# A change to a kernel

A Trainium2 kernel in raw Bass for eight cores. Each change is traced through the code before it is run; then its result is given, and at the end why.

## The inputs

From the reference program:

~~~python
D_MODEL = 1024
BATCH = 16
SEQ = 2048
DEPTH = 1
HEAD_DIM = 64
HEADS_PER_GROUP = 4
DILATION_GROUPS = ((128, 1), (512, 4), (2048, 16))
N_ATT_GROUPS = len(DILATION_GROUPS)
N_ATT_HEADS = N_ATT_GROUPS * HEADS_PER_GROUP
ATT_WIDTH = N_ATT_HEADS * HEAD_DIM
ATT_OUT_WIDTH = HEADS_PER_GROUP * HEAD_DIM
BLOCK = 128
POOL_WINDOWS = (2, 4, 8, 16)
N_POOL_GROUPS = len(POOL_WINDOWS)
POOL_WIDTH = D_MODEL
POOL_GROUP_WIDTH = POOL_WIDTH // N_POOL_GROUPS
IN_WIDTH = 3 * ATT_WIDTH + POOL_WIDTH + 2 * D_MODEL
D_FF = -(-8 * D_MODEL // (3 * 256)) * 256
N_ADA = 6
DEEPNORM_ALPHA = (2.0 * DEPTH) ** 0.25
DEEPNORM_BETA = (8.0 * DEPTH) ** -0.25
LN_EPS = 1e-5
kernel_name = "hybrid_dilated_attn_pool_deepnorm_adaln"
def setup_inputs(seed: int = 0) -> dict:
    key = jax.random.key(seed)
    ks = jax.random.split(key, 20)
    f32 = jnp.float32
    nrm = lambda k, shape, s: jax.random.normal(k, shape, f32) * s
    w_in = nrm(ks[3], (DEPTH, D_MODEL, IN_WIDTH), D_MODEL ** -0.5)
    w_in = w_in.at[:, :, 2 * ATT_WIDTH:3 * ATT_WIDTH].multiply(DEEPNORM_BETA)
    return {
        "x": nrm(ks[0], (BATCH, SEQ, D_MODEL), 1.0),
        "c": nrm(ks[1], (BATCH, D_MODEL), 1.0),
        "w_ada": nrm(ks[2], (DEPTH, D_MODEL, N_ADA * D_MODEL), 0.5 * D_MODEL ** -0.5),
        "b_ada": nrm(ks[4], (DEPTH, N_ADA * D_MODEL), 0.02),
        "w_in": w_in,
        "w_branch_att": nrm(ks[5], (DEPTH, ATT_OUT_WIDTH, D_MODEL), ATT_OUT_WIDTH ** -0.5),
        "w_pool_group": nrm(ks[6], (DEPTH, N_POOL_GROUPS, POOL_GROUP_WIDTH, POOL_GROUP_WIDTH), POOL_GROUP_WIDTH ** -0.5),
        "pool_scale": 1.0 + nrm(ks[7], (DEPTH, POOL_WIDTH), 0.1),
        "w_branch_pool": nrm(ks[8], (DEPTH, POOL_WIDTH, D_MODEL), POOL_WIDTH ** -0.5),
        "w_out": nrm(ks[9], (DEPTH, D_MODEL, D_MODEL), DEEPNORM_BETA * D_MODEL ** -0.5),
        "ln1_g": 1.0 + nrm(ks[10], (DEPTH, D_MODEL), 0.02),
        "ln1_b": nrm(ks[11], (DEPTH, D_MODEL), 0.02),
        "w_gate": nrm(ks[12], (DEPTH, D_MODEL, D_FF), D_MODEL ** -0.5),
        "w_up": nrm(ks[13], (DEPTH, D_MODEL, D_FF), D_MODEL ** -0.5),
        "w_down": nrm(ks[14], (DEPTH, D_FF, D_MODEL), DEEPNORM_BETA * D_FF ** -0.5),
        "ln2_g": 1.0 + nrm(ks[15], (DEPTH, D_MODEL), 0.02),
        "ln2_b": nrm(ks[16], (DEPTH, D_MODEL), 0.02),
    }
~~~

## The kernel

This version passes the check below. Parts that the changes do not touch are left out, as marked.

~~~python
import contextlib
import math
from collections import namedtuple
import numpy as np
import concourse.bass as bass
import concourse.mybir as mybir
from concourse.ap import AP
from concourse.bass_utils import run_bass_kernel_spmd
F32 = mybir.dt.float32
BF16 = mybir.dt.bfloat16
ALU = mybir.AluOpType
AF = mybir.ActivationFunctionType
# ... lines 13 to 15 left out
S = 2048
# ... lines 17 to 25 left out
POOL_W = (2, 4, 8, 16)
NW = 6
# ... lines 28 to 40 left out
def const_tables():
# ... lines 42 to 44 left out
    diff = np.where(c < 128, c - k, 128 + (c - 128) - k)
# ... lines 46 to 69 left out
        for _ in range(per):
# ... lines 71 to 73 left out
def spread(fill, n):
    out = []
    done = 0
    for i in range(n):
        upto = (len(fill) * (i + 1) + n - 1) // n
        out.append(fill[done:upto])
        done = upto
    return out
class WorkOrder:
# ... lines 83 to 137 left out
    def qk_units(self, b, ph):
        return [[("qk", b, ph, tt, mc)] for tt in range(4) for mc in range(2)]
    def v_units(self, b, g):
        return [[("v", b, g, pr)] for pr in range(8)]
# ... lines 142 to 147 stand in the diff
    def sequence(self, b, fills):
        if b == 0:
            self.put([("xtile", 0)])
            for i in range(2):
                self.put([("mod", 4 + i), ("mod", i), ("scale1", i)])
            self.put([("xtile", tt) for tt in range(1, 4)] + [("consts1",)])
            for i in range(2, 4):
                self.put([("mod", 4 + i), ("mod", i), ("scale1", i)])
                self.put([("hmod", 0, m) for m in range(4 * (i - 2), 4 * (i - 1))])
            qk, vv = self.qk_units(b, 0), self.v_units(b, 0)
            for tt in range(4):
                for i in range(2):
                    self.put(qk[2 * tt + i])
# ... lines 161 to 166 left out
        mods = [[("mod", it)] for it in range(8, 24)] if b == 0 else []
        folds = [[("foldget",)], [("foldprep",)]] + [[("fold", m2, q)] for m2 in range(4) for q in range(4)]
# ... lines 169 to 184 left out
                merged.append(f)
                merged += extra[len(extra) * i // 8:len(extra) * (i + 1) // 8]
            dealt += spread(merged, 4)
        pj, bd = zip(*[self.pool_units(b, 0, g) for g in range(4)])
# ... lines 189 to 195 stand in the diff
                tail[3 + i].append(mul[0][i])
        if b > 0:
            for i in range(2):
                late = spread(fills[4 * i:4 * i + 4] if i == 0 else fills[4:], len(dealt[i]))
                dealt[i] = [f for j, f_ in enumerate(dealt[i]) for f in [f_] + late[j]]
        self.attention(b, dealt + tail)
        if b == 0:
            self.put([("scale2",)])
        self.run(bd[3], [inv[1][0], mul[0][3], inv[1][1], mul[1][0], mul[1][1]], 2)
        fills = [inv[1][2], inv[1][3], mul[1][2], mul[1][3]]
# ... lines 206 to 215 stand in the diff
            fill = list(fills[t])
            if t >= 2:
                po, so = divmod(t - 2, 4)
                self.put([("pv", b, po, 2 * so), ("pv", b, po, 2 * so + 1)])
# ... lines 220 to 226 left out
            if t < 24:
                ph, sp = divmod(t, 4)
                for pr in (2 * sp, 2 * sp + 1):
                    self.put([("sc", b, ph, pr)])
# ... lines 231 to 260 left out
    def norm2_units(self, b, hf, part, c0, w, si, lead=1):
# ... lines 262 to 264 left out
        for m in range(KC + 1):
            one = []
# ... lines 267 to 286 left out
    def half(self, b, hf, fills):
# ... lines 288 to 290 left out
        if hf == 1:
            pj, bd = zip(*[self.pool_units(b, 1, g) for g in range(4)])
# ... lines 293 to 386 left out
class Counts:
    def __init__(self, steps):
        self.steps = steps
        self.value = {}
        self.taker = {}
        self.before = {}
        self.bank = {}
# ... lines 394 to 400 left out
        self.total = {}
# ... lines 402 to 405 left out
    def up_by(self, flag, step, n=1):
        self.total[flag] = self.total.get(flag, 0) + n
        self.value[flag, step] = self.total[flag]
    def count_flags(self):
# ... lines 410 to 412 left out
        for s in self.steps:
            k = s[0]
            if k == "feed" and cast_by_pool(s):
                self.up_by("cast", s)
            if k == "hmod":
# ... lines 418 to 423 stand in the diff
                self.up_by(k, s, 2)
            elif k == "scale2":
                self.up_by("scale2", s, 6)
            elif k == "mom":
                self.before[s] = cen.get(s[2], 0)
                self.up_by("mean", s)
                self.up_by("msq", s)
            elif k == "rstd":
                self.before[s] = scl.get(s[2], 0)
                self.up_by("lnvar", s)
                self.up_by("rstd", s)
            elif k == "cen":
                self.up_by("cen", s)
                cen[s[5]] = self.value["cen", s]
            elif k == "scl":
                self.up_by("scl", s)
                scl[s[5]] = self.value["scl", s]
            elif k == "out":
                self.up_by("out", s)
                self.up_by(("do", n_out % 8), s, 16)
                self.out_flag[s] = n_out % 8
                n_out += 1
            elif k == "up":
# ... lines 447 to 449 left out
                self.gate_before[s] = (ups[-5], 1) if same else (("close", s[1], s[2], KC - 1, 1), 0)
            if k == "pp" and s[2] == 0 and s[4] == 3:
                self.up_by("uh", s)
            if (k == "qk" and s[2] == 0) or (k == "v" and s[2] == 0) or k == "pp" or (k == "band" and (s[2] == 1 or s[3] < 2)):
                swap ^= 1
                self.taker[s] = "act" if swap else "dve"
            elif k in ("qk", "v"):
                self.taker[s] = "act"
            elif k == "band":
                self.taker[s] = "dve"
            elif k == "pv":
                self.taker[s] = "act" if s[2] < 2 and s[3] % 2 == 0 else "dve"
# ... lines 462 to 468 stand in the diff
        at = 0
        def fill(name, takings, hold=False):
            nonlocal at
# ... lines 472 to 476 left out
            filled[bk] += 1
            free = taken[bk]
            taken[bk] += takings
            self.bank[name] = Turn(bk, filled[bk], free, extra[bk], taken[bk])
# ... lines 481 to 487 left out
        for s in self.steps:
# ... lines 489 to 521 left out
            elif k in one and (s, 0) not in self.bank:
                for j in range(one[k]):
                    fill((s, j), 1)
        self.banks_filled = filled
    def done(self, step):
# ... lines 527 to 531 left out
    def weights(s):
        k = s[0]
        if k == "mod":
            return [("ada", s[1])]
        if k == "qk":
            return [("qk", s[1], s[2])]
        if k == "v":
# ... lines 539 to 546 stand in the diff
            return [(n, s[1], s[2], s[3] // 2) for n in ("ga", "gb", "fo")]
        if k == "wo":
            return [("wo", s[1], s[2], s[4] // 2)]
        if k == "up" and not (s[1] == NB - 1 and s[2] == 1 and s[3] == len(FGROUPS) - 1):
# ... lines 551 to 558 left out
    def count_loads(self):
# ... lines 560 to 570 left out
        free, landed, held_by = list(range(NW)), [0] * NW, [None] * NW
        self.slot_after = {}
        nxt = 0
        def issue(place):
            nonlocal nxt
            while free and nxt < len(wanted):
                sl, w = free.pop(0), wanted[nxt]
# ... lines 578 to 592 left out
    def wait_ge(self, flag, value):
        if value > self.passed.get(flag.name, 0):
            self.engine.wait_ge(flag, value)
            self.passed[flag.name] = value
class Chip:
# ... lines 598 to 634 left out
    def memory(self):
# ... lines 636 to 638 left out
        self.corr_t = sb("corr_t", [P, 4, 16], F32)
        self.onesm = sb("onesm", [P, P], BF16)
        self.ones_t = sb("ones_t", [P, 64], BF16)
        self.cT_t = sb("cT_t", [P, KC, NB], F32)
# ... lines 643 to 663 left out
        self.t12_t = sb("t12_t", [P, 4, 512], F32)
# ... lines 665 to 669 left out
        self.ybs_f = self.part(self.ybs_t[:].bitcast(F32), 1536, 0, [[512, 3], [1, 512]])
        self.psum = [self.es.enter_context(self.nc.psum_tensor(f"ps{i}", [P, 512], F32)) for i in range(8)]
    def flags(self):
        f = self.flag
        self.full = [f(f"bank_full{i}") for i in range(8)]
        self.taken = [f(f"bank_taken{i}") for i in range(8)]
# ... lines 676 to 684 left out
        self.c1_landed = f("const_landed")
        self.c2_landed = f("bands_landed")
        self.c3_landed = f("later_bias_landed")
        self.cond_ready = f("cond_ready")
# ... lines 689 to 692 left out
        self.h_dve = f("h_by_dve")
        self.exp_ready = f("exp_ready")
        self.keysum_ready = f("key_blocks_summed")
        self.rden_ready = f("rden_ready")
# ... lines 697 to 702 stand in the diff
        self.cast_ready = f("cast_ready")
        self.square_ready = f("square_ready")
        self.pair_ready = f("pair_ready")
        self.stat_seen = f("stat_seen")
# ... lines 707 to 715 left out
    def part(self, t, width, off, dims, p0=0, n=P):
        return AP(t.tensor, t.offset + p0 * width + off, [[width, n]] + [list(d) for d in dims])
    def t1(self, off, dims):
        return self.part(self.T1[:], 8192, off, dims)
    def t2(self, off, dims, p0=0, n=P):
        return self.part(self.T2[:], 8192, off, dims, p0, n)
    def t3(self, off, dims):
        return self.part(self.T3[:], 8192, off, dims)
    def t3f(self, off, dims):
        return self.part(self.T3f, 4096, off, dims)
    def t4(self, off, dims):
        return self.part(self.T4[:], 4096, off, dims)
    def t4b(self, off, dims):
        return self.part(self.T4b, 8192, off, dims)
    def sg(self, off, n):
# ... lines 731 to 736 stand in the diff
        return self.t1(m * 1024 + c0, [[1, w]])
    def h2(self, kk, tt):
        return self.t2(kk * 1024 + tt * 512, [[1, 512]])
# ... lines 740 to 749 left out
    def keysum(self, e, pr, j, n):
        return self.part(self.t12b, 4096, e * 1024 + (pr % 4) * 256 + j * 128, [[1, 128 * n]])
# ... lines 752 to 755 left out
    def stat_wide(self, buf):
        if buf < 3:
            return self.ybs_f[:, buf, :]
# ... lines 759 to 781 left out
def tensor_engine(nc, m, c, steps):
# ... lines 783 to 789 left out
    def landed(w):
        pe.wait_ge(m.w_landed[c.load[w].slot], c.load[w].landed)
        return c.load[w].slot
    def in_sbuf(name):
        t = c.bank[name]
        pe.wait_ge(m.taken[t.bank], t.taken)
# ... lines 796 to 801 left out
    def product(out, pairs):
        for i, (lhsT, rhs) in enumerate(pairs):
            ins = nc.tensor.matmul(out, lhsT, rhs, start=(i == 0), stop=(i == len(pairs) - 1))
        return ins
    for s in steps:
        k = s[0]
        if k == "mod":
            pe.wait_ge(m.cond_ready, 1)
            sl = landed(("ada", s[1]))
            t = opened((s, 0))
            for mc in range(2):
                ins = product(m.psum[t.bank][:, mc * 2:mc * 2 + 2],
                              [(m.w(sl, kk, mc * 128, 128), m.scT_t[:, kk, :]) for kk in range(KC)])
            ins.then_inc(m.full[t.bank], 1)
        elif k == "qk":
            _, b, ph, tt, mc = s
            sl = landed(("qk", b, ph))
            t = opened((s, 0))
            for kk in range(KC):
# ... lines 821 to 824 left out
                ins = nc.tensor.matmul(m.psum[t.bank][:, :], m.w(sl, kk, mc * 128, 128),
                                       m.hT[:, kk, tt * 512:tt * 512 + 512], start=(kk == 0), stop=(kk == KC - 1))
            ins.then_inc(m.full[t.bank], 1)
        elif k == "v":
            _, b, g, pr = s
            sl = landed(("v", b, g))
            h_ready(b, pr // 2 if g == 0 else 3)
            t = opened((s, 0))
            for j in range(2):
                ts = tok_slice(g, 2 * pr + j)
                ins = product(m.psum[t.bank][:, j * 256:j * 256 + 256],
                              [(m.hT[:, kk, ts], m.w(sl, kk, 0, 256)) for kk in range(KC)])
            ins.then_inc(m.full[t.bank], 1)
        elif k == "sc":
# ... lines 839 to 845 left out
            for j in range(2):
                for e in range(2):
                    gb = 2 * pr + j
                    ins = nc.tensor.matmul(
# ... lines 850 to 852 left out
                    if j == 1:
                        ins.then_inc(m.full[ts[e].bank], 1)
        elif k == "pv":
# ... lines 856 to 866 left out
            for j in range(2):
# ... lines 868 to 876 left out
                for e in range(2):
                    every = m.keysum(e, pr, j, 1) if len(keys) > 1 else m.probs(e, pr, j * 256, [[1, 128]])
                    ins = nc.tensor.matmul(m.ps(t.bank, 256 + j * 128, [[1, 128]], 64 * e, 64), m.ones_t[:], every,
                                           start=True, stop=True)
            ins.then_inc(m.full[t.bank], 1)
        elif k == "fold":
            _, m2, q = s
            pe.wait_ge(m.pg_ready, 1)
            sl = landed(("bp", m2))
            t = opened((s, 0))
            for j in range(2):
                g, cc = q, j
                ins = product(m.psum[t.bank][:, j * 256:j * 256 + 256],
                              [(m.pool_map(ec, g, cc * 128, 128), m.w(sl, 2 * g + ec, 0, 256)) for ec in range(2)])
            ins.then_inc(m.full[t.bank], 1)
        elif k == "pp":
            _, b, hf, g, gi = s
            sl = landed(("pi", b, hf, g))
            h_ready(b, 2 * hf + gi // 2)
            t = opened((s, 0))
            for j in range(2):
                tk = hf * HALF + 128 * (2 * gi + j)
# ... lines 899 to 907 stand in the diff
            product(m.psum[t.bank][:, :], [(m.w(sl, kk, cc * 128, 128), m.hT[:, kk, t0:t0 + 512])
                                           for kk in range(KC)]).then_inc(m.full[t.bank], 1)
        elif k == "band":
            _, b, hf, g, cc, tq = s
            pe.wait_ge(m.c2_landed, 32)
            for gi in range(2 * tq + 2):
                in_sbuf((("pp", b, hf, g, gi), 0))
            if hf == 1:
                pe.wait_ge(m.uh_ready, c.value["uh", ("pp", b, 0, g, 3)])
            t = opened((s, 0))
            for i in range(4):
                tau = 1 + 4 * tq + i
                opening = hf == 0 and tau == 1
                ins = nc.tensor.matmul(
                    m.psum[t.bank][:, i * 128:i * 128 + 128], m.u_t[:, g % 2, tau, cc * 128:cc * 128 + 128],
                    m.bands_t[:, g * 3 + (2 if opening else 0), :], start=True, stop=opening)
                if not opening:
                    src = m.uh_t[:, g, cc * 128:cc * 128 + 128] if tau == 1 else m.u_t[:, g % 2, tau - 1, cc * 128:cc * 128 + 128]
                    ins = nc.tensor.matmul(m.psum[t.bank][:, i * 128:i * 128 + 16], src,
                                           m.bands_t[:, g * 3 + 1, 0:16], start=False, stop=True)
            ins.then_inc(m.full[t.bank], 1)
        elif k == "gate":
            _, b, hf, mo, tt = s
            sa, sb = landed(("ga", b, hf, mo // 2)), landed(("gb", b, hf, mo // 2))
# ... lines 932 to 934 left out
            for j, sl in enumerate((sa, sb)):
                t = opened((s, j))
                product(m.psum[t.bank][:, :], [(m.w(sl, kk, fo, 128), m.hT[:, kk, t0:t0 + 512])
# ... lines 938 to 942 left out
            product(m.psum[t.bank][:, :], [(m.watt[:, kc, mo * 128:mo * 128 + 128], m.attT[:, kc, t0:t0 + 512])
                                           for kc in range(2)]).then_inc(m.full[t.bank], 1)
        elif k == "close":
            _, b, hf, mo, tt = s
# ... lines 947 to 953 stand in the diff
            product(m.psum[t.bank][:, :], [(m.w(sl, kk, (mo % 2) * 128, 128), m.h2(kk, tt))
                                           for kk in range(KC)]).then_inc(m.full[t.bank], 1)
        elif k == "wo":
            _, b, hf, tt, mo = s
            sl = landed(("wo", b, hf, mo // 2))
            pe.wait_ge(m.merged_ready, c.value["close", ("close", b, hf, KC - 1, tt)])
            t = opened((s, 0))
            product(m.psum[t.bank][:, :], [(m.w(sl, kk, (mo % 2) * 128, 128), m.t3(kk * 1024 + tt * 512, [[1, 512]]))
                                           for kk in range(KC)]).then_inc(m.full[t.bank], 1)
        elif k == "stat":
            for fed, halved, first, last in s[1]:
# ... lines 965 to 972 left out
                if first:
                    for j in range(len(ts)):
                        opened((key, j))
                for j in range(2):
# ... lines 977 to 980 left out
                    ins = nc.tensor.matmul(out, lh, m.stat_buf(buf, j, w), start=first, stop=last)
                    if last and not (halved and j == 0):
                        ins.then_inc(m.full[t.bank], 1)
            if not last:
                ins.then_inc(m.stat_seen, 1)
        elif k == "upk":
            _, b, hf, tt, kk = s
            for fl in range(3):
                for j, n in enumerate(("wg", "wu")):
                    sl = landed((n, b, hf, fl // 2))
# ... lines 991 to 995 left out
        elif k == "upend":
            _, b, hf, tt = s
            pe.wait_ge(m.h2_ready, c.value["h2", ("h2", b, hf, KC - 1, tt)])
            for fl in range(3):
                for j, n in enumerate(("wg", "wu")):
                    sl = c.load[n, b, hf, fl // 2].slot
                    t = c.bank[("up", b, hf, 0, fl, tt), j]
                    for kk in (KC - 2, KC - 1):
                        ins = nc.tensor.matmul(m.psum[t.bank][:, :], m.w(sl, kk, (fl % 2) * 128, 128), m.h2(kk, tt),
                                               start=False, stop=(kk == KC - 1))
                    ins.then_inc(m.full[t.bank], 1)
        elif k == "up" and not is_block(s):
# ... lines 1008 to 1010 left out
            for j, n in enumerate(("wg", "wu")):
# ... lines 1012 to 1015 left out
                else:
                    sl = landed((n, b, hf, f // 2))
# ... lines 1018 to 1020 left out
        elif k in ("down", "downa"):
# ... lines 1022 to 1025 left out
            sl = landed(("wd", b, hf, fg, mo // 2))
            t = c.bank[name, 0] if k == "down" and split else opened((name, 0))
            for kf in range(split) if k == "downa" else range(split, nf):
# ... lines 1029 to 1032 left out
                ins = nc.tensor.matmul(m.psum[t.bank][:, 0:w], m.w(sl, kf, (mo % 2) * 128, 128), m.act(kf, c0, w),
                                       start=(kf == 0), stop=(kf == nf - 1))
            if k == "down":
                ins.then_inc(m.full[t.bank], 1)
def scalar_engine(nc, m, c, steps):
    act = Lane(nc.scalar)
    def filled(name):
        t = c.bank[name]
        act.wait_ge(m.full[t.bank], t.full)
        return t
# ... lines 1043 to 1051 left out
    nc.scalar.activation(m.scT_t[:], m.cT_t[:], AF.Silu).then_inc(m.cond_ready, 1)
    for s in steps:
# ... lines 1054 to 1060 left out
        elif k == "expset":
            act.wait_ge(m.ones_ready, 3)
            act.wait_ge(m.cond_ready, 1)
            nc.scalar.activation(m.cT_t[:, 0, 0:1], m.eps_t[:], AF.Exp)
        elif k == "qk" and c.taker[s] == "act":
# ... lines 1066 to 1069 left out
            else:
                nc.scalar.copy(dst, src).then_inc(m.taken[t.bank], 1)
        elif k == "v" and c.taker[s] == "act":
            t = filled((s, 0))
            nc.scalar.copy(m.t3(s[3] * 512, [[1, 512]]), m.psum[t.bank][:, :]).then_inc(m.taken[t.bank], 1)
        elif k == "ex":
# ... lines 1076 to 1080 left out
            for j0, nj, w in ([(0, 2, ws[0])] if ws[0] == ws[1] else [(0, 1, ws[0]), (1, 1, ws[1])]):
                ins = nc.scalar.activation(m.probs(e, pr, j0 * 256, [[256, nj], [1, w]]),
                                           m.t4(to + j0 * 256, [[256, nj], [1, w]]), AF.Exp)
            ins.then_inc(m.exp_ready, 1)
# ... lines 1085 to 1109 left out
        elif k == "pp":
            _, b, hf, g, gi = s
            t = c.bank[s, 0]
            if c.taker[s] == "act":
                filled((s, 0))
                act.wait_ge(m.fold_landed[g % 2], 32)
                nc.scalar.copy(m.u_t[:, g % 2, 1 + 2 * gi:3 + 2 * gi, :],
                               m.psum[t.bank][:, :].rearrange("p (a c) -> p a c", c=256)).then_inc(m.taken[t.bank], 1)
            if hf == 0 and gi == 3:
                act.wait_ge(m.taken[t.bank], t.taken)
                nc.scalar.copy(m.uh_t[:, g, :], m.u_t[:, g % 2, 8, :]).then_inc(m.uh_ready, 1)
        elif k == "pq":
            _, b, hf, cc, tq = s
# ... lines 1123 to 1127 left out
            t = filled((s, 0))
            if hf == 0 and tq == 1:
                if b > 0:
                    act.wait_ge(m.diff_ready, c.value["diff", ("diff", b - 1, 1, cc, 0)])
# ... lines 1132 to 1137 stand in the diff
            nc.scalar.activation(m.t2((2 * g + cc) * 1024 + tq * 512, [[1, 512]]), m.psum[t.bank][:, :], AF.Copy,
                                 scale=1.0 / POOL_W[g]).then_inc(m.taken[t.bank], 1)
# ... lines 1140 to 1146 stand in the diff
            elif b + hf > 0:
                t = c.bank[last_up(b, hf), 1]
                act.wait_ge(m.taken[t.bank], t.taken)
            t = filled((s, 0))
            nc.scalar.activation(m.sg_t[:, si, :], m.psum[t.bank][:, :], AF.Sigmoid).then_inc(m.taken[t.bank], 1)
            if mo > 0:
                t = c.bank[("close", b, hf, mo - 1, tt), 0]
                act.wait_ge(m.taken[t.bank], t.taken)
            t = filled((s, 1))
            nc.scalar.activation(m.sg_t[:, si + 1, :], m.psum[t.bank][:, :], AF.Sigmoid).then_inc(m.taken[t.bank], 1)
        elif k == "feed":
# ... lines 1158 to 1161 left out
            if not cast_by_pool(s):
                nc.scalar.copy(m.stat_buf(buf, 0, w), m.y(mo, c0, w))
# ... lines 1164 to 1170 left out
        elif k == "mom":
# ... lines 1172 to 1175 left out
            if (key, 1) in c.bank:
                filled((key, 1))
                t = filled((key, 0))
                nc.scalar.copy(m.st_t[:, mean, 0:w], m.psum[t.bank][:, 0:w]).then_inc(m.mean_ready, 1)
                nc.scalar.activation(m.st_t[:, 0, 0:w], m.psum[t.bank][:, 0:w], AF.Square).then_inc(m.msq_ready, 1)
            else:
# ... lines 1182 to 1184 left out
                nc.scalar.copy(m.st_t[64:128, mean, :], m.psum[t.bank][0:64, :]).then_inc(m.mean_ready, 1)
# ... lines 1186 to 1208 left out
        elif k == "x1":
            _, b, hf, mo, tt = s
            act.wait_ge(m.c1_landed, 64)
# ... lines 1212 to 1220 left out
        elif k == "lnset":
            act.wait_ge(m.ones_ready, 3)
            act.wait_ge(m.cond_ready, 1)
# ... lines 1224 to 1230 left out
def vector_engine(nc, m, c, steps):
    dve = Lane(nc.vector)
    def filled(name):
        t = c.bank[name]
        dve.wait_ge(m.full[t.bank], t.full)
        return t
    def in_sbuf(name):
        t = c.bank[name]
        dve.wait_ge(m.taken[t.bank], t.taken)
# ... lines 1240 to 1242 left out
    for s in steps:
        k = s[0]
        if k == "mod":
# ... lines 1246 to 1248 left out
            nc.vector.tensor_tensor(
                m.modT[:, j0:j0 + 2, :], m.psum[t.bank][:, 0:4].rearrange("p (j b) -> p j b", b=NB),
                m.badaT_t[:, j0:j0 + 2].unsqueeze(2).broadcast_to([P, 2, NB]), ALU.add).then_inc(m.taken[t.bank], 1)
        elif k == "scale1":
# ... lines 1253 to 1255 left out
            nc.vector.tensor_scalar(m.A1[:, 2 * i:2 * i + 2, :], m.modT[:, 8 + 2 * i:10 + 2 * i, :], 1.0, None,
                                    ALU.add).then_inc(m.scale1_ready, 1)
        elif k == "hmod" and s[2] % 2 == 1:
# ... lines 1259 to 1261 left out
            nc.vector.tensor_scalar(m.hT[:, mo, tt * 512:tt * 512 + 512], m.x_stage(tt, mo), m.A1[:, mo, 0:1],
                                    m.modT[:, mo, 0:1], ALU.mult, ALU.add).then_inc(m.h_dve, 1)
        elif k == "hcv":
# ... lines 1265 to 1268 left out
            nc.vector.tensor_scalar(m.hT[:, mo, tt * 512:tt * 512 + 512], m.t3f(q * 2048 + tt * 512, [[1, 512]]),
                                    m.A1[:, mo, b:b + 1], m.modT[:, mo, b:b + 1], ALU.mult, ALU.add).then_inc(m.h_dve, 1)
        elif k == "qk" and c.taker[s] == "dve":
            t = filled((s, 0))
            src, dst = qk_places(m, s, t.bank)
            if s[4] == 0:
                nc.vector.tensor_scalar(dst, src, 0.125, None, ALU.mult).then_inc(m.taken[t.bank], 1)
# ... lines 1276 to 1280 left out
        elif k == "sc":
# ... lines 1282 to 1284 left out
            dve.wait_ge(m.c1_landed, 64)
            if g > 0:
                dve.wait_ge(m.c3_landed, 16)
            for e in range(2):
# ... lines 1289 to 1294 left out
                for j0, nj, w in ([(0, 2, ws[0])] if ws[0] == ws[1] else [(0, 1, ws[0]), (1, 1, ws[1])]):
                    ins = nc.vector.tensor_tensor(
                        m.t4(to + j0 * 256, [[256, nj], [1, w]]), m.ps(t.bank, j0 * 256, [[256, nj], [1, w]]),
                        m.bias_t[:, h:h + 1, 0:w].broadcast_to([P, nj, w]), ALU.add)
                ins.then_inc(m.taken[t.bank], 1)
        elif k == "pv" and c.taker[s] == "dve":
# ... lines 1301 to 1320 left out
            nc.vector.tensor_tensor(dst, src, dst, ALU.add).then_inc(m.taken[t.bank], 1)
        elif k == "att":
            _, b, hp, q = s
            dve.wait_ge(m.rden_ready, c.value["rden", ("rden", b, hp, q)])
            in_sbuf((("pv", b, 4 + hp, 7), 0))
            nc.vector.tensor_tensor(
                m.attT[:, hp, q * 512:q * 512 + 512], m.t1(hp * 4096 + q * 512, [[1, 512]]),
                m.t1(hp * 4096 + 2048 + q * 512, [[1, 512]]), ALU.mult).then_inc(m.att_ready, 1)
        elif k == "diff":
            _, b, hf, cc, tq = s
            in_sbuf((("pq", b, hf, cc, 0), 0))
            in_sbuf((("pq", b, hf, cc, tq), 0))
            u, o = cc * 1024 + tq * 512, cc * 1024 + tq * 512
            if tq == 1:
                nc.vector.tensor_tensor(m.t2(o, [[1, 512]]), m.sg(u - 1, 512), m.sg(u, 512),
                                        ALU.subtract).then_inc(m.diff_ready, 1)
            else:
                if hf == 1:
                    in_sbuf((("pq", b, 0, cc, 1), 0))
# ... lines 1340 to 1345 stand in the diff
            for ec in range(2):
# ... lines 1347 to 1360 stand in the diff
        elif k == "band" and c.taker[s] == "dve":
            _, b, hf, g, cc, tq = s
            t = filled((s, 0))
            o = (2 * g + cc) * 1024 + tq * 512
            if hf == 0 and tq == 0:
                dve.wait_ge(m.c1_landed, 64)
                nc.vector.tensor_scalar(m.t2(o + 16, [[1, 496]]), m.psum[t.bank][:, 16:512], 1.0 / POOL_W[g], None, ALU.mult)
                nc.vector.tensor_tensor(m.t2(o, [[1, 16]]), m.psum[t.bank][:, 0:16], m.corr_t[:, g, :],
                                        ALU.mult).then_inc(m.taken[t.bank], 1)
            else:
                nc.vector.tensor_scalar(m.t2(o, [[1, 512]]), m.psum[t.bank][:, :], 1.0 / POOL_W[g], None,
                                        ALU.mult).then_inc(m.taken[t.bank], 1)
        elif k == "scale2":
            for it in range(8, 24):
                in_sbuf((("mod", it), 0))
            dve.wait_ge(m.c1_landed, 64)
            v = nc.vector
            v.tensor_scalar(m.A2[:], m.modT[:, 32:40, :], 1.0, None, ALU.add).then_inc(m.scale2_ready, 1)
            dve.wait_ge(m.scale2_ready, 1)
            v.tensor_tensor(m.G2[:], m.A2[:], m.prm[:, 0, :].unsqueeze(2).broadcast_to([P, KC, NB]),
                            ALU.mult).then_inc(m.scale2_ready, 1)
            v.tensor_tensor(m.B2[:], m.A2[:], m.prm[:, 1, :].unsqueeze(2).broadcast_to([P, KC, NB]),
                            ALU.mult).then_inc(m.scale2_ready, 1)
            dve.wait_ge(m.scale2_ready, 3)
            v.tensor_tensor(m.B2[:], m.B2[:], m.modT[:, 24:32, :], ALU.add).then_inc(m.scale2_ready, 1)
            v.tensor_scalar(m.GA[:, 0, :, :], m.modT[:, 16:24, :], 1.0 / ALPHA, None, ALU.mult).then_inc(m.scale2_ready, 1)
            v.tensor_scalar(m.GA[:, 1, :, :], m.modT[:, 40:48, :], 1.0 / ALPHA, None, ALU.mult).then_inc(m.scale2_ready, 1)
        elif k == "gate":
            _, b, hf, mo, tt = s
            t = c.bank[s, 0]
# ... lines 1391 to 1396 stand in the diff
        elif k == "close":
            _, b, hf, mo, tt = s
            t = c.bank[("gate",) + s[1:], 1]
            dve.wait_ge(m.taken[t.bank], t.taken)
            t = filled((s, 0))
            nc.vector.tensor_tensor(m.t12_t[:, 2 * tt + 1, :], m.psum[t.bank][:, :], m.sg_t[:, 2 * tt + 1, :],
                                    ALU.mult).then_inc(m.taken[t.bank], 1)
            in_sbuf((("gate",) + s[1:], 2))
            in_sbuf((s, 0))
            nc.vector.tensor_tensor(m.t3(mo * 1024 + tt * 512, [[1, 512]]), m.t12_t[:, 2 * tt, :],
                                    m.t12_t[:, 2 * tt + 1, :], ALU.add).then_inc(m.merged_ready, 1)
        elif k in ("wo", "down"):
# ... lines 1409 to 1421 left out
            nc.vector.scalar_tensor_tensor(m.y(mo, c0, w), m.psum[t.bank][:, 0:w], m.GA[:, gi, mo, b:b + 1], m.y(mo, c0, w),
                                           ALU.mult, ALU.add).then_inc(m.taken[t.bank], 1)
# ... lines 1424 to 1437 left out
        elif k == "scl":
# ... lines 1439 to 1442 left out
            nc.vector.tensor_tensor(y, y, m.st_t[:, 1 + 2 * si, 0:w], ALU.mult).then_inc(m.scl_done, 1)
        elif k == "up":
# ... lines 1445 to 1448 left out
            nc.vector.tensor_tensor(m.act(fl, tt * 512, 512), m.psum[t.bank][:, :], m.sg_t[:, c.gate_place[s], :],
                                    ALU.mult).then_inc(m.taken[t.bank], 1)
def pool_engine(nc, m, c, steps):
# ... lines 1452 to 1454 left out
    def load(w):
        sl = c.load[w].slot
# ... lines 1457 to 1469 left out
        nc.gpsimd.dma_start(out=dst.rearrange("p (k c) -> p k c", c=256), in_=src).then_inc(m.w_landed[sl], 16)
    for w in c.loads_behind.get(-1, ()):
        load(w)
    for i, s in enumerate(steps):
# ... lines 1474 to 1476 left out
        elif s[0] == "late_w":
            q = s[1]
            t = c.bank[("gate", NB - 1, 1, KC - 1, 1), 1]
# ... lines 1480 to 1482 left out
        elif s[0] == "keysum":
            _, b, ph, pr = s
            n = 8 * ph + pr
            if b + n >= 4:
                t = c.bank[("pv", b - (n < 4), (n - 4) % 32 // 8, (n - 4) % 8), 0] if n >= 4 else c.bank[("pv", b - 1, 5, 7), 0]
                pool.wait_ge(m.full[t.bank], t.full)
            pool.wait_ge(m.exp_ready, c.value["ex", ("ex", b, ph, pr, 1)])
            j0 = 0 if (2 * pr) % NBLK[ph // 2] > 0 else 1
            for e in range(2):
                nc.gpsimd.tensor_tensor(m.keysum(e, pr, j0, 2 - j0).rearrange("p (j q) -> p j q", q=128),
# ... lines 1493 to 1498 stand in the diff
            if end and end[0] == "stat":
                pool.wait_ge(m.stat_seen, c.value["stat", end[1]])
            elif end and end[0] == "pair":
                pool.wait_ge(m.pair_ready, c.value["pair", end[1]])
# ... lines 1503 to 1507 left out
        elif s[0] == "pair":
# ... lines 1509 to 1519 left out
            nc.gpsimd.tensor_tensor(m.stat_buf(buf, 0, w), m.y(2 * i2, c0, w), m.y(2 * i2 + 1, c0, w),
                                    ALU.add).then_inc(m.pair_ready, 1)
            pool.wait_ge(m.square_ready, c.value["square", odd])
            nc.gpsimd.tensor_tensor(m.stat_buf(buf, 1, w), m.stat_wide(even[5]), m.stat_wide(odd[5]),
                                    ALU.add).then_inc(m.pair_ready, 1)
        for w in c.loads_behind.get(i, ()):
            load(w)
def sync_engine(nc, m, c, steps):
    sp = Lane(nc.sync)
    sp.engine.dma_start(out=m.cT_t[:], in_=m.cT).then_inc(m.c0_landed, 16)
    sp.engine.dma_start(out=m.badaT_t[:], in_=m.b_adaT).then_inc(m.c0_landed, 16)
    for s in steps:
        k = s[0]
        if k == "xtile":
            tt = s[1]
            if tt == 1:
                behind = c.load[c.wanted[5]]
                sp.wait_ge(m.w_landed[behind.slot], behind.landed)
# ... lines 1538 to 1546 left out
        elif k == "consts1":
            nc.sync.dma_start(out=m.prm[:, 0:4, :], in_=m.lnT).then_inc(m.c1_landed, 16)
            nc.sync.dma_start(out=m.prm[:, 4, :], in_=m.pscaleT).then_inc(m.c1_landed, 16)
            nc.sync.dma_start(out=m.corr_t[:], in_=m.corr_d).then_inc(m.c1_landed, 16)
            nc.sync.dma_start(out=m.bias_t[:, 0:4, :], in_=m.bias_d[:, 0:4, :]).then_inc(m.c1_landed, 16)
        elif k == "consts3":
            behind = c.load["qk", 0, 1]
            sp.wait_ge(m.w_landed[behind.slot], behind.landed)
# ... lines 1555 to 1592 left out
    for d in range(8):
        sp.wait_ge(m.out_landed[d], c.total["do", d])
def qk_places(m, s, bk):
    _, b, ph, tt, mc = s
# ... lines 1597 to 1607 left out
def y_step(key, mo, c0, w):
    b, hf, nrm, part = key
# ... lines 1610 to 1633 left out
def make_in_maps(inputs):
# ... lines 1635 to 1644 left out
    qk = np.concatenate([np.concatenate([q[:, 128 * i:128 * i + 128], kk[:, 128 * i:128 * i + 128]], axis=1) for i in range(6)], axis=1)
# ... lines 1646 to 1677 left out
~~~

## The check

Each version is built for the chip and then run in the instruction-level simulator with its race detector on. The run must end, and the outputs must be finite and agree with the reference within bounds. A version can fail by a data race, a semaphore race, a deadlock, NaN or inf, wrong values, a read of memory that it has not written, or a refusal by the build. The simulator fills memory that was never written with NaN and refuses most reads of bytes that still belong to an earlier tile.

## Change 1, to the kernel above

~~~diff
--- before.py
+++ after.py
@@ -142,6 +142,8 @@
     def pool_units(self, b, hf, g):
         if g == 0:
             return [[("pq", b, hf, cc, tq), ("diff", b, hf, cc, tq)] for cc in range(2) for tq in range(2)], []
+        if g == 1:
+            return [[("pq4", b, hf, cc, tq), ("diff4", b, hf, cc, tq)] for cc in range(2) for tq in range(2)], []
         proj = [[("pp", b, hf, g, gi)] for gi in range(4)]
         band = [[("band", b, hf, g, cc, tq)] for cc in range(2) for tq in range(2)]
         return proj, band
@@ -189,7 +191,7 @@
         inv = [[[("rden", b, hp, q)] for q in range(4)] for hp in range(2)]
         mul = [[[("att", b, hp, q)] for q in range(4)] for hp in range(2)]
         mixed = self.pooled(pj, bd)
-        tail = [[f for u in mixed[a:z] for f in u] for a, z in ((0, 2), (2, 4), (4, 6), (6, 8), (8, 10), (10, 12))]
+        tail = [[f for u in mixed[a:z] for f in u] for a, z in ((0, 3), (3, 5), (5, 7), (7, 8), (8, 10), (10, 12))]
         for i in range(4):
             tail[2 + i].append(inv[0][i])
             if i < 3:
@@ -206,10 +208,8 @@
         fills = self.half(b, 0, fills)
         return self.half(b, 1, fills)
     def pooled(self, pj, bd):
-        out = [[p, d] for p, d in zip(pj[0], pj[1])]
-        for g in range(2, 4):
-            out += [[p, d] for p, d in zip(pj[g], bd[g - 1])]
-        return out
+        out = [[u] for u in pj[0]] + [[p, q] for p, q in zip(pj[2], pj[1])]
+        return out + [[p, d] for p, d in zip(pj[3], bd[2])]
     def attention(self, b, fills):
         values = {ph: self.v_units(b, ph // 2 + 1) for ph in (1, 3)}
         for t in range(26):
@@ -418,6 +418,11 @@
                 self.up_by("h_act" if s[2] % 2 == 0 else "h_dve", s)
             elif k == "hcv":
                 self.up_by("h_dve", s)
+            elif k == "diff4":
+                self.up_by("shift", s, 3)
+                if s[2] == 0 and s[4] == 0:
+                    self.up_by("lead", s, 2)
+                self.up_by("diff", s)
             elif k in ("scale1", "diff", "ex", "att", "close", "feed", "square", "h2", "x1", "foldprep"):
                 self.up_by(k, s)
             elif k in ("rden", "pair", "keysum"):
@@ -462,7 +467,7 @@
             if k == "band" and s[2] == 0 and s[5] == 0:
                 self.taker[s] = "dve"
     def count_banks(self):
-        one = {"mod": 1, "qk": 1, "v": 1, "sc": 2, "pv": 1, "fold": 1, "pp": 1, "pq": 1, "band": 1, "gate": 3, "close": 1,
+        one = {"mod": 1, "qk": 1, "v": 1, "sc": 2, "pv": 1, "fold": 1, "pp": 1, "pq": 1, "pq4": 1, "band": 1, "gate": 3, "close": 1,
                "wo": 1, "down": 1, "up": 2}
         filled, taken, extra = [0] * 8, [0] * 8, [None] * 8
         held = [False] * 8
@@ -539,8 +544,8 @@
             return [("v", s[1], s[2])]
         if k == "pp":
             return [("pi", s[1], s[2], s[3])]
-        if k == "pq":
-            return [("pi", s[1], s[2], 0)]
+        if k in ("pq", "pq4"):
+            return [("pi", s[1], s[2], 1 if k == "pq4" else 0)]
         if k == "fold":
             return [("bp", s[1])]
         if k in ("gate", "close"):
@@ -697,6 +702,8 @@
         self.att_ready = f("att_ready")
         self.uh_ready = f("uh_ready")
         self.diff_ready = f("token_difference_ready")
+        self.shift_done = f("shifted_sum_done")
+        self.lead_done = f("leading_sum_done")
         self.pg_ready = f("pool_map_ready")
         self.merged_ready = f("merged_ready")
         self.fed = f("stat_fed")
@@ -731,6 +738,10 @@
         return self.part(self.sg_t[:], 2048, off, [[1, n]])
     def hist(self, cc):
         return self.cT_t[:, 4 + cc, 0:1]
+    def hist4(self, cc):
+        return self.part(self.cT_t[:], 16, 1 + 3 * cc, [[1, 3]])
+    def row4(self, n, off, w):
+        return self.part(self.t12_t[:], 2048, 640 * (n % 3) + off, [[1, w]])
     def ps(self, bk, off, dims, p0=0, n=P):
         return self.part(self.psum[bk][:], 512, off, dims, p0, n)
     def y(self, m, c0, w):
@@ -899,9 +910,9 @@
                 ins = product(m.psum[t.bank][:, j * 256:j * 256 + 256],
                               [(m.hT[:, kk, tk:tk + 128], m.w(sl, kk, 0, 256)) for kk in range(KC)])
             ins.then_inc(m.full[t.bank], 1)
-        elif k == "pq":
+        elif k in ("pq", "pq4"):
             _, b, hf, cc, tq = s
-            sl = landed(("pi", b, hf, 0))
+            sl = landed(("pi", b, hf, 1 if k == "pq4" else 0))
             h_ready(b, 2 * hf + tq)
             t = opened((s, 0))
             t0 = hf * HALF + tq * 512
@@ -947,7 +958,8 @@
             sl = landed(("fo", b, hf, mo // 2))
             for cc in range(2):
                 pe.wait_ge(m.diff_ready, c.value["diff", ("diff", b, hf, cc, tt)])
-            for g in range(1, 4):
+                pe.wait_ge(m.diff_ready, c.value["diff", ("diff4", b, hf, cc, tt)])
+            for g in range(2, 4):
                 for cc in range(2):
                     in_sbuf((("band", b, hf, g, cc, tt), 0))
             t = opened((s, 0))
@@ -1132,6 +1144,14 @@
                 act.wait_ge(m.cond_ready, 1)
                 nc.scalar.copy(m.hist(cc), m.psum[t.bank][:, 511:512])
             nc.scalar.copy(m.sg(cc * 1024 + tq * 512, 512), m.psum[t.bank][:, :]).then_inc(m.taken[t.bank], 1)
+        elif k == "pq4":
+            _, b, hf, cc, tq = s
+            n = 2 * cc + tq
+            t = filled((s, 0))
+            if n == 3:
+                act.wait_ge(m.diff_ready, c.value["diff", ("diff4", b, hf, 0, 0)])
+                act.wait_ge(m.shift_done, c.value["shift", ("diff4", b, hf, 0, 1)])
+            nc.scalar.copy(m.row4(n, 3, 512), m.psum[t.bank][:, :]).then_inc(m.taken[t.bank], 1)
         elif k == "band" and c.taker[s] == "act":
             _, b, hf, g, cc, tq = s
             t = filled((s, 0))
@@ -1140,7 +1160,7 @@
         elif k == "gate":
             _, b, hf, mo, tt = s
             si = 2 * tt
-            act.wait_ge(m.diff_ready, c.value["diff", ("diff", b, hf, 1, 1)])
+            act.wait_ge(m.diff_ready, c.value["diff", ("diff4", b, hf, 1, 1)])
             if mo > 0:
                 t = c.bank[("gate", b, hf, mo - 1, tt), 2]
                 act.wait_ge(m.taken[t.bank], t.taken)
@@ -1340,6 +1360,26 @@
                 nc.vector.tensor_tensor(m.t2(o, [[1, 1]]), m.hist(cc) if hf == 1 else m.sg(u, 1), m.sg(u, 1), ALU.subtract)
                 nc.vector.tensor_tensor(m.t2(o + 1, [[1, 511]]), m.sg(u, 511), m.sg(u + 1, 511),
                                         ALU.subtract).then_inc(m.diff_ready, 1)
+        elif k == "diff4":
+            _, b, hf, cc, tq = s
+            n = 2 * cc + tq
+            first = hf == 0 and tq == 0
+            in_sbuf((("pq4", b, hf, cc, tq), 0))
+            dve.wait_ge(m.shift_done, c.value["shift", s])
+            v, out = nc.vector, (2 + cc) * 1024 + tq * 512
+            c0 = 16 if first else 0
+            ins = v.scalar_tensor_tensor(m.t2(out + c0, [[1, 512 - c0]]), m.row4(n, 3 + c0, 512 - c0), -3.0,
+                                         m.ybs_f[:, n % 2, c0:512], ALU.mult, ALU.add)
+            if first:
+                dve.wait_ge(m.c1_landed, 64)
+                lead = m.ybs_f[:, n % 2, 0:16]
+                done = c.value["lead", s] - 2
+                v.tensor_tensor(lead, lead, m.row4(n, 3, 16), ALU.add).then_inc(m.lead_done, 1)
+                dve.wait_ge(m.lead_done, done + 1)
+                v.scalar_tensor_tensor(lead, lead, 4.0, m.corr_t[:, 1, :], ALU.mult, ALU.mult).then_inc(m.lead_done, 1)
+                dve.wait_ge(m.lead_done, done + 2)
+                ins = v.scalar_tensor_tensor(m.t2(out, [[1, 16]]), m.row4(n, 3, 16), -4.0, lead, ALU.mult, ALU.add)
+            ins.then_inc(m.diff_ready, 1)
         elif k == "foldprep":
             dve.wait_ge(m.pg_landed, 16)
             dve.wait_ge(m.c1_landed, 64)
@@ -1347,14 +1387,14 @@
                 for g in range(4):
                     ins = nc.vector.tensor_scalar(m.pool_map(ec, g, 0, 256), m.sg(ec * 1024 + g * 256, 256),
                                                   m.prm[:, 4, 2 * g + ec:2 * g + ec + 1],
-                                                  1.0 / POOL_W[g] if g == 0 else 1.0, ALU.mult, ALU.mult)
+                                                  1.0 / POOL_W[g] if g < 2 else 1.0, ALU.mult, ALU.mult)
             ins.then_inc(m.pg_ready, 1)
         elif k == "pp" and c.taker[s] == "dve":
             _, b, hf, g, gi = s
             t = filled((s, 0))
             dve.wait_ge(m.fold_landed[g % 2], 32)
             for gg in (g - 2, g + 2):
-                if 1 <= gg < 4 and (hf == 1 or gg < g):
+                if 2 <= gg < 4 and (hf == 1 or gg < g):
                     dve.wait_ge(m.uh_ready, c.value["uh", ("pp", b, 0, gg, 3)])
             nc.vector.tensor_copy(m.u_t[:, g % 2, 1 + 2 * gi:3 + 2 * gi, :],
                                   m.psum[t.bank][:, :].rearrange("p (a c) -> p a c", c=256)).then_inc(m.taken[t.bank], 1)
@@ -1391,6 +1431,8 @@
             dve.wait_ge(m.taken[t.bank], t.taken)
             if mo > 0:
                 dve.wait_ge(m.merged_ready, c.value["close", ("close", b, hf, mo - 1, tt)])
+            else:
+                dve.wait_ge(m.diff_ready, c.value["diff", ("diff4", b, hf, 1, 1)])
             t = filled((s, 2))
             nc.vector.tensor_tensor(m.t12_t[:, 2 * tt, :], m.psum[t.bank][:, :], m.sg_t[:, 2 * tt, :],
                                     ALU.mult).then_inc(m.taken[t.bank], 1)
@@ -1493,6 +1535,29 @@
                                         m.probs(e, pr, j0 * 256, [[256, 2 - j0], [1, 128]]),
                                         m.probs(e, pr, j0 * 256 - 128, [[256, 2 - j0], [1, 128]]),
                                         ALU.add).then_inc(m.keysum_ready, 1)
+        elif s[0] == "diff4":
+            _, b, hf, cc, tq = s
+            n = 2 * cc + tq
+            t = c.bank[("pq4", b, hf, cc, tq), 0]
+            pool.wait_ge(m.taken[t.bank], t.taken)
+            if n >= 2:
+                pool.wait_ge(m.diff_ready, c.value["diff", ("diff4", b, hf, 0, n - 2)])
+            done = c.value["shift", s] - 3
+            v, total = nc.gpsimd, m.ybs_f[:, n % 2, :]
+            if hf == 0 and tq == 0:
+                v.memset(m.row4(n, 0, 3), 0.0).then_inc(m.shift_done, 1)
+            else:
+                pool.wait_ge(m.cond_ready, 1)
+                if tq == 1:
+                    t = c.bank[("pq4", b, hf, cc, 0), 0]
+                    pool.wait_ge(m.taken[t.bank], t.taken)
+                v.tensor_copy(m.row4(n, 0, 3), m.hist4(cc) if tq == 0 else m.row4(n - 1, 512, 3)).then_inc(m.shift_done, 1)
+            if hf == 0 and tq == 1:
+                v.tensor_copy(m.hist4(cc), m.row4(n, 512, 3))
+            pool.wait_ge(m.shift_done, done + 1)
+            v.tensor_tensor(total, m.row4(n, 2, 512), m.row4(n, 1, 512), ALU.add).then_inc(m.shift_done, 1)
+            pool.wait_ge(m.shift_done, done + 2)
+            v.tensor_tensor(total, total, m.row4(n, 0, 512), ALU.add).then_inc(m.shift_done, 1)
         elif s[0] == "feed" and cast_by_pool(s):
             _, key, mo, c0, w, buf = s
             end = c.buffer_free[s]
~~~

### Trace

1. Hunks in order.
- `pool_units`: group 1 becomes four `pq4`/`diff4` units and an empty band list.
- `tail`: cuts become (0,3),(3,5),(5,7),(7,8),(8,10),(10,12).
- `pooled`: four group-0 units, then `pp` 2 with `pq4`, then `pp` 3 with band 2.
- `count_flags`: `shift` +3, `lead` +2 at the start of a sequence, `diff` +1.
- `count_banks`, `weights`: `pq4` takes one bank and slot `("pi",b,hf,1)`.
- `flags`: two new semaphores. `hist4` lies in `cT_t`, `row4` in `t12_t`.
- PE: `pq4` product; `close` waits on `diff4` and on bands 2 and 3.
- ACT: `pq4` copy; gate wait moved to `diff4`.
- DVE: `diff4`; group-1 scale 1/4; `pp` loop bound 2; gate wait at mo 0.
- Pool: `diff4` sums into `ybs_f[:, n % 2]`.

2. Do the unit shapes hold? `pj[0]` gives 4 entries, `zip(pj[2], pj[1])` 4, `zip(pj[3], bd[2])` 4, so 12, which the last cut (10,12) exhausts. Entries are lists of units, as before, and `for f in u` flattens them. `bd[1]` is empty and `pooled` never pairs it; `bd[3]` still runs after attention. The use of `pj, bd` in `half` is left out.

3. Is the arithmetic right? The row holds 3 history values, then 512 tokens at offset 3. Offsets 2, 1 and 0 over 512 give x[t-1], x[t-2], x[t-3]. DVE adds -3x, giving sum4 - 4x, and `1.0 / POOL_W[g] if g < 2` supplies 1/4. Group 0 follows the same pattern: x[t-1]-x[t], scaled 1/2. For the first 16 tokens, lead = (sum3 + x)·4·corr, then -4x is added; with corr equal to one over the count, the scaled result is mean minus x. The contents of `corr_t` are left out, but the band code multiplies its opening 16 columns by it where it otherwise multiplies by 1/POOL_W, which is that meaning.

4. Bounds. `row4` starts at 0, 640, 1280; the last element is 1280+514 = 1794 < 2048. `hist4` covers floats 1..3 and 4..6 of 16. `hist(cc)` is at 8 and 10, and `expset` writes float 0. No overlap, and nothing is read beyond the row. The Silu read of `cT_t` comes before the first `hist4` write through `pool.wait_ge(m.cond_ready, 1)`, taken at tq 1.

5. Who writes history before its read? Trips for hf 0: n=0 memsets row 0 pads; n=1 copies row 0's 512..514 after waiting for that bank's taken, and saves its own last three to `hist4(0)`; n=2 memsets row 2; n=3 uses row 0 again, copies from row 2, saves `hist4(1)`. For hf 1, n=0 and n=2 read `hist4(0)` and `hist4(1)`. The save carries no increment. It is Pool to Pool, and each core reads its own 16 partitions, so the Trainium skill's warning about different Q7 cores does not apply. Moreover the next `pool.wait_ge(m.shift_done, done + 2)` waits on an instruction behind the save in the same per-core FIFO.

6. Does n=3 overwrite row 0 too early? Row 0 readers are DVE in `diff4` n=0, Pool sums of n=0 and Pool's copy in n=1. ACT waits for diff of (0,0), which itself follows shift of n=0, and for shift of (0,1). All closed. Totals alternate 0,1,0,1, and n≥2 waits for diff n-2. Across halves, ACT's gate waits for `diff4 (1,1)`, later `pq4` copies follow on ACT, and Pool waits for their taken, so n=0 of the next half is ordered.

7. Semaphore counts. Pool increments shift exactly 3 in both branches: memset or copy, then two adds. DVE gives `lead` 2 for hf 0, tq 0, at n=0 and n=2. `done = c.value["lead", s] - 2` is 0 then 2. `diff_ready` is incremented by DVE alone in step order for both kinds. Each new flag has one incrementing engine.

8. DVE inside the first trip: the 496-column operation and the lead chain touch disjoint columns. `lead` is read after `done + 1`, then after `done + 2`, so each read-after-write has its wait. The uncounted 496-column write precedes the counted final operation on a strict FIFO.

9. Could `t12_t` still hold key sums? Key sums fill bf16 elements up to 2047, floats 0..1023, overlapping rows 0 and 1. The `% 32` in the keysum wait implies phases 0 to 3, and with group 2 one block has no earlier key. The last reader is `pv` phase 3, at t = 17. `pq4` n=0 is in `mixed[4]`, tail[1], t = 21. PE matmuls complete in program order, as the Trainium skill's TensorE page states, so ACT's full wait on `pq4` covers those reads. For hf 1, gate and close of half 0 used `t12_t`; their last read raises `merged_ready`, which `wo` on PE waits for before the later `pq4`.

10. Does the new output hit live T2 bytes? `diff4` writes 2048..4095, formerly band 1's place, one tail slot earlier for the first unit. Phase-4 scores finish issuing at t = 19. Where q and k lie is in omitted lines of `qk_places`. Any PE read issued earlier is ordered by the `pq4` full wait. Band 2 stays at tail[4], t = 24, after the last scores at t = 23.

11. Is `ybs_f` free? `stat_wide(buf)` for buf < 3 uses it, so statistics share these bytes. Earlier PE statistic reads are covered by PE order. Later feeds come after the gates' `diff_ready` wait on ACT or after DVE's y updates. A fault needs a feed and its stat to straddle `diff4`. In half 1 the fills from half 0 could run beside it; their composition is left out. `norm2_units` takes `si` and runs KC+1 trips, which resembles the applying stage (cen, scl) rather than feeding, though this does not settle it.

12. Removed waits: with `2 <= gg`, no group meets the test any more (g=2 gives 0, 4; g=3 gives 1, 5). Does DVE at hf 1 overwrite `u_t[:, 0, 8]` while ACT's `uh` copy of hf 0 reads it? Between them DVE's gate step waits on taken counts that ACT's sigmoids raise, and ACT runs them after the copy in its FIFO. Closed. PE band reads of hf 0 precede hf 1's `pp` on PE.

13. Operands: Pool touches only SBUF; every DVE input pair starts at partition 0. `pq4` reads PSUM on ACT in fp32. `weights` names the load that `landed` asks for, and two `pi` slots of six are held together. Every wait points to an earlier step or to an earlier part of the same step, so no cycle forms.

14. Weighing: no printed line shows a fault. The riskiest new access is Pool's write to `ybs_f`, closed against earlier readers by `pool.wait_ge(m.taken[t.bank], t.taken)` and against later feeds by the gate's `diff4` wait; the omitted half-1 schedule is the remaining doubt, and would show as a race. The forecast is a pass.

Verdict before the run: it passes the check (chance of passing: 70 in 100).

### Result

The version passed the check. It also gave the right result on a Trainium2 chip.

## Why change 1 passed

A near version failed with a data race:

~~~text
RaceCondition: Single-core race (core 0)
WRITE(t12_t) without proper synchronization with prior op READ(t12_t) which is Pool instruction #128, but this WRITE is only synchronized with Pool instructions through #127.
Prior Instruction I-575 :  PL TensorCopy out=[dt.float32@cT_t_set+4:[[16, 128], [1, 3]]] in=[dt.float32@t12_t_set+512:[[2048, 128], [1, 3]]]  update:S[shifted_sum_done]++1
Current Instruction I-17992 : DVE TensorTensor out=[dt.float32@t12_t_set+512:[[2048, 128], [1, 512]]] in=[dt.float32@ps6_set:[[512, 128], [1, 512]], dt.float32@sg_t_set+512:[[2048, 128], [1, 512]]] op=AluOpType.mult  update:S[bank_taken6]++1
~~~

From that version to this one (the hunks that bear on the fault; 2 others are left out):

~~~diff
--- before.py
+++ after.py
@@ -420,5 +420,5 @@
                 self.up_by("h_dve", s)
             elif k == "diff4":
-                self.up_by("shift", s, 4 if s[2] == 0 and s[4] == 1 else 3)
+                self.up_by("shift", s, 3)
                 if s[2] == 0 and s[4] == 0:
                     self.up_by("lead", s, 2)
@@ -1366,5 +1366,5 @@
             first = hf == 0 and tq == 0
             in_sbuf((("pq4", b, hf, cc, tq), 0))
-            dve.wait_ge(m.shift_done, c.value["shift", s] - (1 if hf == 0 and tq == 1 else 0))
+            dve.wait_ge(m.shift_done, c.value["shift", s])
             v, out = nc.vector, (2 + cc) * 1024 + tq * 512
             c0 = 16 if first else 0
@@ -1543,5 +1543,5 @@
             if n >= 2:
                 pool.wait_ge(m.diff_ready, c.value["diff", ("diff4", b, hf, 0, n - 2)])
-            done = c.value["shift", s] - (4 if hf == 0 and tq == 1 else 3)
+            done = c.value["shift", s] - 3
             v, total = nc.gpsimd, m.ybs_f[:, n % 2, :]
             if hf == 0 and tq == 0:
@@ -1553,10 +1553,10 @@
                     pool.wait_ge(m.taken[t.bank], t.taken)
                 v.tensor_copy(m.row4(n, 0, 3), m.hist4(cc) if tq == 0 else m.row4(n - 1, 512, 3)).then_inc(m.shift_done, 1)
+            if hf == 0 and tq == 1:
+                v.tensor_copy(m.hist4(cc), m.row4(n, 512, 3))
             pool.wait_ge(m.shift_done, done + 1)
             v.tensor_tensor(total, m.row4(n, 2, 512), m.row4(n, 1, 512), ALU.add).then_inc(m.shift_done, 1)
             pool.wait_ge(m.shift_done, done + 2)
             v.tensor_tensor(total, total, m.row4(n, 0, 512), ALU.add).then_inc(m.shift_done, 1)
-            if hf == 0 and tq == 1:
-                v.tensor_copy(m.hist4(cc), m.row4(n, 512, 3)).then_inc(m.shift_done, 1)
         elif s[0] == "feed" and cast_by_pool(s):
             _, key, mo, c0, w, buf = s
~~~

The easiest place to break is Pool's uncounted save `v.tensor_copy(m.hist4(cc), m.row4(n, 512, 3))`. At n = 3 it reads `t12_t` floats 512..514, and later DVE's `close` with tt = 0 writes `m.t12_t[:, 2 * tt + 1, :]`, floats 512..1023.

Here the save stands before both counted adds. `dve.wait_ge(m.shift_done, c.value["shift", s])` asks for the last add's count. Pool's queue is strict FIFO per core, and an instruction completes only when all eight cores have finished, as the GPSIMD page states. The last add's count therefore covers the save, and DVE has passed that wait before `close`.

The near version put the save last, gave it a fourth increment, and let DVE wait for that count minus 1. The message names the pair. The Pool TensorCopy reads `t12_t_set+512` into `cT_t_set+4`, which is `hist4(1)`, so n = 3. DVE's write from `sg_t_set+512` is the `close` product. DVE was synchronized only through #127, the add before save #128. After n = 3 no later `diff4` of that half supplied another `shift_done` wait; n = 1 was covered by its successors.

The deciding rule, from code and message: an engine that overwrites bytes which another engine has read must, where no barrier stands between the two, have waited for a count that covers that last read. The reordered units do not bear on it.

The trace in hindsight. The forecast was right. Two are incomplete. In step 7, "0 then 2" holds for the first sequence only, since the totals run on and the second gives 4 then 6. In step 10, the third `diff4` unit also comes one tail slot earlier, in tail[2] instead of tail[3]. Neither bears on the fault.

Step 5 came closest: it saw that the save "carries no increment" but ordered it only Pool to Pool. Step 6 listed row 0's readers for ACT's overwrite, not the n = 3 save against DVE's later `close`, so the risk the near version exposed was never closed. Step 14 ranked `ybs_f` highest instead.

Steps 10, 11 and 13 rested on omitted code: `qk_places`, the half-1 fills, and the load schedule behind "two `pi` slots of six are held together". The pass shows no race or deadlock from them under the simulator; the separate chip run gave the right result.

To carry over. When a Pool helper copy reads a buffer that DVE later reuses, check that the Pool count DVE waits for is raised by that copy or by a Pool compute instruction after it, especially on the last trip, where no later wait covers it.
